# A change to a kernel

A Trainium2 kernel in Tile. Each change is traced through the code before it is run; then its result is given, and at the end why.

## The inputs

From the reference program:

~~~python
D_MODEL = 1024
BATCH = 1
SEQ = 1024
DEPTH = 2
GRID_W = 64
CTX_LEN = 256
HEAD_DIM = 64
N_GROUPS = 4
GROUP_W = D_MODEL // N_GROUPS
HEADS_A = GROUP_W // HEAD_DIM
KV_A = HEADS_A // 2
HEADS_B = GROUP_W // HEAD_DIM
KV_B = HEADS_B // 2
D_HYENA = GROUP_W
D_FNET = GROUP_W
FNET_GROUP_DIM = 64
FNET_GROUPS = D_FNET // FNET_GROUP_DIM
WINDOW = 128
BLOCK = 128
ROPE_THETA = 10000.0
HYENA_BANDS = 8
HYENA_EMB = 2 * HYENA_BANDS + 1
HYENA_HIDDEN = 64
HYENA_FAST_DECAY = 0.3
HYENA_SLOW_DECAY = 1.5
HYENA_TARGET = 1e-2
D_FF = ((8 * D_MODEL // 3 + 63) // 64) * 64
PROJ_SIZES = (HEADS_A * HEAD_DIM, KV_A * HEAD_DIM, KV_A * HEAD_DIM,
              HEADS_B * HEAD_DIM, KV_B * HEAD_DIM, KV_B * HEAD_DIM,
              3 * D_HYENA, D_FNET)
D_PROJ = sum(PROJ_SIZES)
DEEPNORM_ALPHA = (2 * DEPTH) ** 0.25
DEEPNORM_BETA = (8 * DEPTH) ** -0.25
LN_EPS = 1e-6
NEG_INF = -1e30
kernel_name = "hybrid_dit_parallel_groups"
~~~

The reference program's inputs, by name, type and shape:

~~~text
x: float32 [1, 1024, 1024]
c: float32 [1, 1024]
ctx: float32 [1, 256, 1024]
c_ctx: float32 [1024]
w_ada: float32 [2, 1024, 6144]
b_ada: float32 [2, 6144]
w_in: float32 [2, 1024, 2048]
sink_a: float32 [2, 4]
q_norm_g: float32 [2, 64]
k_norm_g: float32 [2, 64]
hy_conv_w: float32 [2, 3, 768]
hy_conv_b: float32 [2, 768]
hy_f_w1: float32 [2, 17, 64]
hy_f_b1: float32 [2, 64]
hy_f_freq: float32 [2, 64]
hy_f_w2: float32 [2, 64, 64]
hy_f_b2: float32 [2, 64]
hy_f_w3: float32 [2, 64, 512]
hy_skip: float32 [2, 256]
fnet_w: float32 [2, 256, 256]
fnet_b: float32 [2, 256]
out_norm_g: float32 [2, 1024]
w_out: float32 [2, 1024, 1024]
b_out: float32 [2, 1024]
ln1_g: float32 [2, 1024]
ln1_b: float32 [2, 1024]
ffn_w_up: float32 [2, 1024, 5504]
ffn_b_up: float32 [2, 5504]
ffn_conv_w: float32 [2, 3, 5504]
ffn_conv_b: float32 [2, 5504]
ffn_w_down: float32 [2, 2752, 1024]
ffn_b_down: float32 [2, 1024]
ln2_g: float32 [2, 1024]
ln2_b: float32 [2, 1024]
~~~

## The kernel

This version passes the check below. Parts that the changes do not touch are left out, as marked.

~~~python
import math
from contextlib import ExitStack
import numpy as np
import concourse.bass as bass
import concourse.bass_isa as bass_isa
import concourse.tile as tile
from concourse import mybir
from concourse._compat import with_exitstack
FT = mybir.dt.float32
FR = mybir.dt.float32r
F16 = mybir.dt.float16
BF = mybir.dt.bfloat16
I32 = mybir.dt.int32
AF = mybir.ActivationFunctionType
OP = mybir.AluOpType
AX = mybir.AxisListType
PSUM = bass.MemoryType.PSUM
DRAM = bass.MemoryType.DRAM
D = 1024
L = 1024
LC = 256
NX = 8
NCT = 2
NT = NX + NCT
DFF = 2752
NJ = 22
# ... lines 27 to 32 stand in the diff
class Kernel:
    def __init__(self, ctx, tc, a, dbg=None, upto=None):
        self.ctx, self.tc, self.nc, self.a = ctx, tc, tc.nc, a
        self.dbg = dbg or {}
        self.upto = upto
    def pool(self, name, es=None, bufs=1, space=None, side=None):
        kw = {} if space is None else {"space": space}
        if side:
            kw["side"] = side
        if space is not DRAM:
            kw["reuse_waits"] = "tile"
        return (es or self.ctx).enter_context(self.tc.tile_pool(name=name, bufs=bufs, **kw))
# ... lines 45 to 47 left out
    def pow2(self, bound, pool, name, least=2.0 ** -60, top=15):
# ... lines 49 to 52 left out
        nc.vector.tensor_scalar(t[:, 1], t[:, 2], least, 2.0 ** (1 - top), op0=OP.max, op1=OP.mult)
# ... lines 54 to 57 left out
    def split(self, hi, lo, src, scale, hi_eng="act", lo_eng="dve"):
        nc = self.nc
        if hi_eng == "act":
            nc.scalar.activation(hi, src, AF.Copy, scale=scale)
        else:
            nc.vector.tensor_scalar(hi, src, scale, None, op0=OP.mult)
        nc.vector.scalar_tensor_tensor(lo, src, scale, hi, op0=OP.mult, op1=OP.subtract)
    def consts(self):
# ... lines 66 to 69 left out
        self.identh = p.tile([128, 128], F16, name="identh")
# ... lines 71 to 79 left out
        self.mask = p.tile([128, 2, 128], BF, name="mask")
        nc.vector.tensor_scalar(self.mask, mk, -(2.0 ** 50), None, op0=OP.mult)
        self.bigi = p.tile([128, 128], BF, name="bigi")
        nc.vector.tensor_scalar(self.bigi, self.identf, 2.0 ** 50, None, op0=OP.mult)
        self.dram = self.pool("dram", space=DRAM)
# ... lines 85 to 89 left out
        self.sides = [("left", "right"), ("right", "left")]
# ... lines 91 to 93 left out
    def silu_c(self):
# ... lines 95 to 98 left out
        self.cs = p.tile([128, 8, 32], FT, name="cs")
        nc.vector.memset(self.cs, 0.0)
        for r in range(2):
# ... lines 102 to 108 stand in the diff
            nc.gpsimd.memset(bt, 0.0)
            src = a["b_ada"][l, g * 2048:(g + 1) * 2048].rearrange("(j n) -> j n", j=4)
# ... lines 111 to 117 stand in the diff
                    c = g * 2048 + i * 1024
                    nc.sync.dma_start(w, a["w_ada"][l, kt * 128:(kt + 1) * 128, c:c + 1024])
                    for j in range(2):
                        k = 2 * i + j
                        nc.tensor.matmul(ps[32 * k:32 * k + 32, :], self.cs[:, kt, :], w[:, j * 512:(j + 1) * 512],
                                         start=(kt == 0), stop=(kt == 7))
            row = sp.tile([128, 512], FT, name="adr", bufs=1)
            nc.vector.tensor_add(row, ps, bt)
# ... lines 126 to 132 stand in the diff
                dst = self.mod[l][:, r, g * 16:(g + 1) * 16].rearrange("p (j i) -> p i j", j=4)
                nc.vector.tensor_copy(dst, pt.rearrange("p i (j q) -> p i j q", j=4)[:, :, :, r])
        self.dump(f"mod{l}", self.mod[l])
# ... lines 136 to 145 left out
    def normed(self, xn, xt, sp, eng="dve"):
# ... lines 147 to 149 left out
        if eng == "dve":
            nc.vector.tensor_scalar(xn, xt, mu, r, op0=OP.subtract, op1=OP.mult)
        else:
            nc.vector.scalar_tensor_tensor(mv[:, 4:5], mu, -1.0, r, op0=OP.mult, op1=OP.mult)
            nc.scalar.activation(xn, xt, AF.Identity, scale=r, bias=mv[:, 4:5])
    def h_vectors(self, l, half):
        nc, sp = self.nc, self.cp
# ... lines 157 to 172 left out
    def make_h(self, xns, hh, hl, t0, v, r, tp, pp, tag="hps", bufs=2, eng="act"):
        nc = self.nc
        n = len(xns) * 128
        for kt in range(8):
            ps = pp.tile([128, 512], FT, name=tag, bufs=bufs)
            for i, xn in enumerate(xns):
# ... lines 179 to 181 left out
            nc.scalar.activation(hi, ps[:, :n], AF.Identity, scale=s, bias=b)
            tmp = tp.tile([128, 512], FT, name="htmp", bufs=2)
            if eng == "act":
                nc.scalar.activation(tmp[:, :n], ps[:, :n], AF.Identity, scale=s, bias=b)
            else:
                nc.vector.tensor_scalar(tmp[:, :n], ps[:, :n], s, b, op0=OP.mult, op1=OP.add)
            nc.gpsimd.tensor_tensor(hl[:, kt, t0:t0 + n], tmp[:, :n], hi, op=OP.subtract)
    def begin(self, l):
        self.p1 = ExitStack()
        side = self.sides[l][0]
        hp = self.pool("hp", self.p1, side=side)
        self.H = [hp.tile([128, 8, L + LC], F16, name=n) for n in ("hh", "hl")]
        self.mp = self.pool("mp", self.p1, space=PSUM, side=side)
    def start(self):
        nc = self.nc
        self.begin(0)
        self.bgp = self.pool("bgp", self.p2, bufs=3, space=PSUM, side=self.sides[0][1])
        with ExitStack() as es:
            xp = self.pool("nx", es, bufs=NT)
            tp = self.pool("nt", es, bufs=2)
            sp = self.pool("ns", es, bufs=4)
            xns = []
            def norm(t):
                xt = tp.tile([128, D], FT, name="xt", bufs=3)
                nc.sync.dma_start(xt, self.src(0, t))
                xn = xp.tile([128, D], FT, name="xn")
                self.normed(xn, xt, sp)
# ... lines 209 to 215 stand in the diff
            for t0, n, r in ((0, 4, 0), (4, 4, 0), (8, 2, 1)):
                self.make_h(xns[t0:t0 + n], *self.H, t0 * 128, self.hv[0], r, tp, self.mp, "zps", 3, "dve")
    def load_w(self, src, width, hl_pool, sp, name, kts=8, tag=None):
        nc = self.nc
        hi = hl_pool.tile([128, kts, width], F16, name=(tag or name) + "h")
        lo = hl_pool.tile([128, kts, width], F16, name=(tag or name) + "l")
# ... lines 222 to 225 left out
        for i in range(n):
# ... lines 227 to 229 left out
            raws.append(raw)
# ... lines 231 to 238 left out
        for i in range(n):
            s = slice(i * per, (i + 1) * per)
# ... lines 241 to 243 left out
    def run(self, out):
        for l in range(2):
            self.l = l
            self.p2 = ExitStack()
            if l == 0:
                self.start()
            else:
                self.bgp = self.pool("bgp", self.p2, bufs=3, space=PSUM, side=self.sides[l][1])
            self.project(l)
            self.attend(l)
            self.out_proj(l)
            self.ffn(l, out)
            if self.upto == l:
                self.p1.close()
                return
    def project(self, l):
        nc, a = self.nc, self.a
        A, B = self.sides[l]
        nt = NT if l == 0 else NX
        self.gain_vectors(l)
        d = self.dram
        self.qkv = [{n: d.tile([128] + s, F16, name=f"{n}{ch}{l}") for n, s in
                     (("qT", [4, nt * 128]), ("ql", [4, nt, 64]), ("kT", [2, NT * 128]), ("vh", [2, NT, 65]),
                      ("vl", [2, NT, 64]))} for ch in range(2)]
        self.oTd = [d.tile([128, 8, nt * 128], F16, name=f"oTd{i}{l}") for i in range(2)]
        x0d = d.tile([nt * 128, 256], FT, name=f"x0d{l}")
        self.zfd = [d.tile([128, 2, nt * 128], FT, name=f"zfd{i}{l}") for i in range(2)]
        self.asc = {}
        hh, hl = self.H
        v, hinv, hbound = self.hv
        with ExitStack() as eu:
            u = self.pool("bgu", eu, side=B).tile([128, nt, 256], FT, name="u")
            self.filter_spectrum(l)
            es = self.p1
            wh = self.pool("wh", es, bufs=2, side=A)
            sp = self.pool("ms", es, bufs=2, side=A)
            ef = es.enter_context(ExitStack())
            cp = self.pool("fmc", ef, side=A)
            tp = self.pool("fmt", ef, bufs=2, side=A)
            pp = self.mp
            cw = cp.tile([128, 6, 4], FT, name="cw")
            nc.sync.dma_start(cw, a["k_hycw"][l])
            toks = [(0, 512), (512, 512), (1024, 256)][:3 if nt > NX else 2]
            conv = {}
            def token_major(src, f, dst=None, dst_d=None):
                for t0 in range(0, nt, 4):
                    n = min(4, nt - t0)
                    ps = pp.tile([128, 4, 128], FT, name="ftp", bufs=1)
                    for i in range(n):
                        nc.tensor.transpose(ps[:, i, :], src[:, (t0 + i) * 128:(t0 + i + 1) * 128], self.identf)
                    if dst is not None:
                        nc.scalar.activation(dst[:, t0:t0 + n, f * 128:(f + 1) * 128], ps[:, :n], AF.Copy)
                    else:
                        o = tp.tile([128, 4, 128], FT, name="x0t")
                        nc.scalar.activation(o[:, :n], ps[:, :n], AF.Copy)
                        nc.sync.dma_start(dst_d[t0 * 128:(t0 + n) * 128, f * 128:(f + 1) * 128]
                                          .rearrange("(t p) c -> p t c", p=128), o[:, :n])
            for ch in (6, 5, 4, 7, 2, 3, 0, 1):
# ... lines 302 to 304 left out
                if ch < 4:
                    if ch == 2:
                        ef.close()
                        tp = self.pool("qkv", es, bufs=2, side=A)
                    zb = sp.tile([128, 1], FT, name="zb")
                    nc.vector.scalar_tensor_tensor(zb, self.wmax, 1024.0, hbound, op0=OP.mult, op1=OP.mult)
                    self.qkv_chunk(l, ch, hh, hl, whi, wlo, sc, zb, tp)
                    continue
                for g in range(2):
                    f = (ch - 4) * 2 + g
                    fs = slice(g * 128, (g + 1) * 128)
                    if ch < 7:
                        zs = cp.tile([128, nt * 128], FT, name="zs", bufs=2)
                    for t0, n in toks:
                        c = slice(t0, t0 + n)
                        ps = pp.tile([128, 512], FT, name="zps", bufs=3)
                        self.mm3(ps[:, :n], whi[:, :, fs], wlo[:, :, fs], hh[:, :, c], hl[:, :, c])
                        if ch == 7:
                            zh = tp.tile([128, 512], FR, name="zfh", bufs=1)[:, :n]
                            zl = tp.tile([128, 512], FR, name="zfl", bufs=1)[:, :n]
                            nc.scalar.activation(zh, ps[:, :n], AF.Copy, scale=sc)
                            nc.vector.scalar_tensor_tensor(zl, ps[:, :n], sc, zh.bitcast(FT),
                                                           op0=OP.mult, op1=OP.subtract)
                            nc.sync.dma_start(self.zfd[0][:, g, c], zh.bitcast(FT))
                            nc.sync.dma_start(self.zfd[1][:, g, c], zl.bitcast(FT))
                        else:
                            nc.scalar.activation(zs[:, c], ps[:, :n], AF.Copy, scale=sc)
                    if ch == 7:
                        continue
                    cv = cp.tile([128, nt * 128], FT, name="cv" if ch == 6 else "cx", bufs=2 if ch == 6 else 1)
                    conv[f] = cv
                    nc.scalar.activation(cv, zs, AF.Identity, scale=cw[:, f, 1:2], bias=cw[:, f, 3:4])
                    for t0, n in ((0, L), (L, LC))[:2 if nt > NX else 1]:
# ... lines 338 to 345 left out
                    elif ch == 4:
                        token_major(cv, g, dst_d=x0d)
            self.scores_scale(l)
            with self.tc.high_priority(offset=100000):
# ... lines 350 to 355 stand in the diff
        n = ah.shape[1]
        for kt in range(n):
            nc.tensor.matmul(ps, ah[:, kt], bh[:, kt], start=first and kt == 0, stop=False)
            nc.tensor.matmul(ps, ah[:, kt], bl[:, kt], start=False, stop=False)
            nc.tensor.matmul(ps, al[:, kt], bh[:, kt], start=False, stop=last and kt == n - 1)
    def qkv_chunk(self, l, ch, hh, hl, whi, wlo, sc, zb, tp):
        nc, a = self.nc, self.a
        g, kv = ch // 2, ch % 2
        p, dst, pp = self.cp, self.qkv[g], self.mp
        n = 2 if kv else 4
        w = n * 64
        nq = NT if l == 0 or kv else NX
# ... lines 368 to 377 left out
        S, self.asc[ch] = self.pow2(b, p, "s" + i, least=1.0, top=10)
        if kv:
            Sv, self.asc[ch + 4] = self.pow2(zb, p, "sv" + i, top=15)
        for t0 in range(0, nq, 4):
            m = min(4, nq - t0)
            blk = slice(t0 * 128, (t0 + m) * 128)
            T4 = tp.tile([128, n, 512], F16, name="T4")
            if kv:
                vh4 = tp.tile([128, 2, 4, 65], F16, name="vh4")
                vl4 = tp.tile([128, 2, 4, 64], F16, name="vl4")
                nc.gpsimd.memset(vh4[:, :, :, 64:65], 1.0)
            else:
                ql4 = tp.tile([128, 4, 4, 64], F16, name="ql4")
            for t in range(t0, t0 + m, 2):
                ps = pp.tile([128, 2, 256], FT, name="zps", bufs=3)
                for j in range(2):
                    c = slice((t + j) * 128, (t + j + 1) * 128)
                    self.mm3(ps[:, j], hh[:, :, c], hl[:, :, c], whi, wlo)
                z = tp.tile([128, 2, 256], FT, name="zt")
                nc.scalar.activation(z, ps, AF.Copy, scale=sc)
# ... lines 398 to 408 left out
                if t < NX:
# ... lines 410 to 423 left out
                pt = pp.tile([128, 2 * n, 128], F16, name="tps", bufs=1)
                for j in range(2):
                    s = src[:, j].rearrange("p (h e) -> p h e", e=64)
                    o = t - t0 + j
                    D2 = tp.tile([128, 4, 2, 64], F16, name="D2")[:, :n]
                    if kv:
                        nc.scalar.activation(D2[:, :, 0], s, AF.Copy, scale=S)
                        nc.vector.scalar_tensor_tensor(D2[:, :, 1], s, S, D2[:, :, 0], op0=OP.mult, op1=OP.subtract)
                        vv = z[:, j, 128:256].rearrange("p (h e) -> p h e", h=2)
                        self.split(vh4[:, :, o, 0:64], vl4[:, :, o], vv, Sv)
                    else:
                        nc.scalar.activation(D2, s[:, :, None, :].to_broadcast([128, 4, 2, 64]), AF.Copy, scale=S)
                        nc.vector.scalar_tensor_tensor(ql4[:, :, o], s, S, D2[:, :, 0], op0=OP.mult, op1=OP.subtract)
                    for h in range(n):
                        nc.tensor.transpose(pt[:, 2 * h + j], D2[:, h].rearrange("p a e -> p (a e)"), self.identh)
                nc.scalar.activation(T4[:, :, (t - t0) * 128:(t - t0 + 2) * 128],
                                     pt.rearrange("p (h j) d -> p h (j d)", h=n), AF.Copy)
            nc.sync.dma_start(dst["kT" if kv else "qT"][:, :, blk], T4[:, :, :m * 128])
            if kv:
                nc.sync.dma_start(dst["vh"][:, :, t0:t0 + m], vh4[:, :, :m])
                nc.sync.dma_start(dst["vl"][:, :, t0:t0 + m], vl4[:, :, :m])
            else:
                nc.sync.dma_start(dst["ql"][:, :, t0:t0 + m], ql4[:, :, :m])
    def scores_scale(self, l):
        nc, a, p = self.nc, self.a, self.cp
        self.al = []
        for g in range(2):
            al = p.tile([128, 4], FT, name=f"al{g}{l}")
            nc.vector.tensor_mul(al[:, 0:1], self.asc[2 * g], self.asc[2 * g + 1])
            nc.vector.tensor_scalar(al[:, 0:1], al[:, 0:1], 0.125, None, op0=OP.mult)
            nc.vector.reciprocal(al[:, 1:2], al[:, 0:1])
            nc.vector.tensor_scalar(al[:, 2:3], al[:, 1:2], 7.0, None, op0=OP.mult)
            self.al.append(al)
        self.sink = p.tile([128, 4], FT, name=f"sink{l}")
        nc.sync.dma_start(self.sink, bcast(a["sink_a"][l]))
        nc.vector.tensor_scalar(self.sink, self.sink, self.al[0][:, 1:2], None, op0=OP.mult)
    def attend(self, l):
        nc = self.nc
        A, B = self.sides[l]
        with ExitStack() as es:
            tp = self.pool("atm", es, bufs=2, side=A)
# ... lines 465 to 471 stand in the diff
            self.H2 = [h2.tile([128, 8, nt * 128], F16, name=n) for n in ("h2h", "h2l")]
            self.woe = ExitStack()
            self.load_wo(l, self.pool("wo", self.woe, side=B))
    def att_main(self, l, tp, pt, rest):
        nc, a = self.nc, self.a
        nq = NT if l == 0 else NX
        tgroups = ((0, 8), (8, 2))[:2 if nq > NX else 1]
        blocks = ((0, 4), (4, 4), (8, 2))[:3 if nq > NX else 2]
        units = {}
        og = {}
        def unit(ch, kv):
            s, d = {}, self.qkv[ch]
            for n, shape in (("qT", [128, 2, nq * 128]), ("kT", [128, NT * 128]), ("k2", [128, NT * 128]),
                             ("qlT", [128, 2, nq * 128]), ("ql", [128, 2, nq, 66]), ("vh", [128, NT, 65]),
                             ("vl", [128, NT, 64])):
                s[n] = tp.tile(shape, F16, name=n)
            hs = slice(2 * kv, 2 * kv + 2)
            nc.sync.dma_start(s["qT"], d["qT"][:, hs])
            nc.sync.dma_start(s["kT"], d["kT"][:, kv])
            nc.sync.dma_start(s["ql"][:, :, :, 0:64], d["ql"][:, hs])
            nc.sync.dma_start(s["k2"][0:64], d["kT"][0:64, kv])
            nc.gpsimd.memset(s["k2"][64:66], 8.0)
            nc.gpsimd.memset(s["k2"][64:65], 2.0 ** 15)
            nc.sync.dma_start(s["vh"], d["vh"][:, kv])
            nc.sync.dma_start(s["vl"], d["vl"][:, kv])
            s["es"] = tp.tile([128, nq, 2], FT, name="es")
            return s
        def top(ch, h):
            if h % 2 == 0:
                units[ch, h // 2] = unit(ch, h // 2)
            s, al, sink = units[ch, h // 2], self.al[ch], self.sink
            qT, kT, ql, qlT = s["qT"], s["kT"], s["ql"], s["qlT"]
            j = h % 2
            M = tp.tile([128, nq, 3], FT, name="M")
            nc.gpsimd.memset(M, -3e38)
            for t in range(nq):
                qb = qT[:, j, t * 128:(t + 1) * 128]
                if t >= NX:
                    parts = [(8, 10)]
                elif ch == 0:
                    parts = [(max(t - 1, 0), min(t + 2, NX)), (8, 10)]
                else:
                    parts = [(0, 4), (4, 8), (8, 10)]
                for i, (k0, k1) in enumerate(parts):
                    ps = pt.tile([128, 512], FT, name="mps", bufs=2)
                    n = (k1 - k0) * 128
                    masks = [(b, m) for b, m in ((t - 1, 1), (t + 1, 0)) if 0 <= b < NX] \
                        if ch == 0 and t < NX and i == 0 else []
                    nc.tensor.matmul(ps[:, :n], qb, kT[:, k0 * 128:k1 * 128], start=True, stop=not masks,
                                     skip_group_check=bool(masks))
                    for b, m in masks:
                        nc.tensor.matmul(ps[:, (b - k0) * 128:(b - k0 + 1) * 128], self.bigi, self.mask[:, m],
                                         start=False, stop=True, skip_group_check=True)
                    nc.vector.tensor_reduce(M[:, t, i:i + 1], ps[:, :n], axis=AX.X, op=OP.max)
            m = tp.tile([128, 3, nq], FT, name="mm")
            nc.vector.tensor_reduce(m[:, 0], M, axis=AX.X, op=OP.max)
            if ch == 0:
                nc.vector.tensor_scalar(m[:, 0], m[:, 0], sink[:, h:h + 1], None, op0=OP.max)
            nc.vector.tensor_scalar(m[:, 1], m[:, 0], al[:, 2:3], None, op0=OP.subtract)
            nc.vector.tensor_scalar(ql[:, j, :, 64], m[:, 1], -(2.0 ** -15), None, op0=OP.mult)
            nc.vector.scalar_tensor_tensor(m[:, 2], ql[:, j, :, 64], 2.0 ** 15, m[:, 1], op0=OP.mult, op1=OP.add)
            nc.vector.tensor_scalar(ql[:, j, :, 65], m[:, 2], -0.125, None, op0=OP.mult)
            if ch == 0:
                nc.vector.tensor_scalar(m[:, 0], ql[:, j, :, 64], 2.0 ** 15, sink[:, h:h + 1],
                                        op0=OP.mult, op1=OP.add)
# ... lines 537 to 591 stand in the diff
                nc.vector.reciprocal(d, d)
            else:
                nc.vector.reciprocal(d, po[:, :nb, 64])
            nc.vector.tensor_scalar(d, d, self.asc[2 * ch + 5], None, op0=OP.mult)
            if h == 0 and b0 == 0:
                og[ch] = tp.tile([128, nq, 256], FT, name="og", bufs=1)
# ... lines 598 to 621 stand in the diff
        gn = p.tile([128, 8], FT, name=f"gn{l}")
        nc.sync.dma_start(gn, a["k_ong"][l])
        b = p.tile([128, 2], FT, name=f"gnb{l}")
        nc.vector.tensor_reduce(b[:, 0:1], gn, axis=AX.X, op=OP.max, apply_absolute_value=True)
        nc.vector.tensor_scalar(b[:, 0:1], b[:, 0:1], 16.0, None, op0=OP.mult)
        self.allmax(b[:, 1:2], b[:, 0:1])
# ... lines 628 to 634 stand in the diff
            st = tp.tile([128, 6], FT, name="gst", bufs=2)
            nc.vector.bn_stats(st, o[:, t0 + t])
            nc.vector.bn_aggr(mv[:, t], st)
        ms = tp.tile([128, 2, 4], FT, name="gms", bufs=2)[:, :, :n]
        nc.vector.tensor_mul(ms[:, 0], mv[:, :, 0], mv[:, :, 0])
        nc.vector.scalar_tensor_tensor(ms[:, 0], ms[:, 0], EPS, mv[:, :, 1], op0=OP.add, op1=OP.add)
        nc.gpsimd.tensor_tensor(ms[:, 1], ms[:, 0], self.mhalf[:, :n], op=OP.pow)
        whole = hl is not None
        if not whole:
            hl = tp.tile([128, 2, 2, 512], F16, name="fin", bufs=2)
# ... lines 645 to 651 stand in the diff
                c0, c1, na = (0, L, NX) if t0 < NX else (L, L + LC, NCT)
                s0 = t0 if t0 < NX else t0 - NX
                dst = [hl[:, x, i, c0:c1].rearrange("p (d c) -> p c d", c=na)[:, s0:s0 + n] for x in range(2)]
            else:
                dst = [hl[:, x, i, :n * 128].rearrange("p (c d) -> p c d", c=n) for x in range(2)]
            gs = self.gn[:, 2 * g + i:2 * g + i + 1]
            nc.scalar.activation(dst[0], ps[:, :n], AF.Copy, scale=gs)
            nc.vector.scalar_tensor_tensor(dst[1], ps[:, :n], gs, dst[0], op0=OP.mult, op1=OP.subtract)
        if not whole:
            for x in range(2):
                nc.sync.dma_start(self.oTd[x][:, 2 * g:2 * g + 2, t0 * 128:(t0 + n) * 128], hl[:, x, :, :n * 128])
# ... lines 663 to 669 left out
    def load_wo(self, l, p):
        nc, a = self.nc, self.a
        self.wo = []
        for i in range(2):
# ... lines 674 to 676 left out
            self.wo.append((whi, wlo, sc))
    def out_proj(self, l):
        nc, a = self.nc, self.a
        A, B = self.sides[l]
        nt = NT if l == 0 else NX
        with ExitStack() as es:
            cp = self.pool("oc", es, side=A)
            sp = self.pool("os", es, bufs=4, side=A)
            tp = self.pool("ot", es, bufs=2, side=A)
            xp = self.pool("ox", es, bufs=5, side=A)
            pp = self.pool("opp", es, bufs=2, space=PSUM, side=A)
# ... lines 688 to 690 left out
            for r, g in enumerate(gate):
                t = cp.tile([128, D], FT, name=f"rgb{r}")
                nc.gpsimd.tensor_tensor(t, g, bt, op=OP.mult)
                gb.append(t)
# ... lines 695 to 700 left out
            for t0, n, r in ((0, 4, 0), (4, 4, 0), (8, 2, 1))[:3 if nt > NX else 2]:
                oh, ol = (tp.tile([128, 8, 512], F16, name=f"oT{i}") for i in range(2))
                for x, o in enumerate((oh, ol)):
                    nc.sync.dma_start(o[:, :, :n * 128], self.oTd[x][:, :, t0 * 128:(t0 + n) * 128])
                xns = []
                for t in range(n):
                    ps = pp.tile([128, 1024], FT, name="ops")
                    c = slice(t * 128, (t + 1) * 128)
# ... lines 709 to 722 left out
                    xns.append(xn)
                self.make_h(xns, *self.H2, t0 * 128, v, r, tp, pp)
        self.woe.close()
    def src(self, l, t):
        a = self.a
        if l == 0:
            return a["x"][t * 128:(t + 1) * 128] if t < NX else a["ctx"][(t - NX) * 128:(t - NX + 1) * 128]
        return self.xd[1][t * 128:(t + 1) * 128]
    def ffn(self, l, out):
        nc, a = self.nc, self.a
        A, B = self.sides[l]
        nt = NT if l == 0 else NX
        nn = nt * 128
        hh, hl = self.H2
        groups = [[21]] + [list(range(i, i + GRP)) for i in range(0, 21, GRP)]
        with ExitStack() as es:
            fp = self.pool("fa", es, side=A)
            acc = fp.tile([128, nt, D], FT, name="acc")
# ... lines 741 to 745 left out
            sp = self.pool("fs", es, bufs=4, side=A)
            gp = self.pool("fg", es, bufs=1, side=A)
            wd = self.pool("fwd", es, bufs=1, side=A)
            dp = self.pool("fdp", es, bufs=2, space=PSUM, side=A)
            eup = es.enter_context(ExitStack())
            wh = self.pool("fwh", eup, bufs=3, side=A)
            tp = self.pool("ft", eup, bufs=3, side=A)
            g3 = self.pool("fg3", eup, bufs=4, side=A)
            pp = self.pool("fp", eup, bufs=2, space=PSUM, side=A)
# ... lines 755 to 761 left out
            def up(col, src, early=False):
# ... lines 763 to 766 left out
                parts = [(pp.tile([128, 1024], FT, name="ux"), 0, L)]
                if nt > NX:
                    parts.append((pp.tile([128, 512], FT, name="uc"), L, LC))
                runs = [(ps[:, o:o + min(512, n)], t0 + o, min(512, n)) for ps, t0, n in parts for o in range(0, n, 512)]
                for rs in ([[r] for r in runs] if early else [runs]):
                    for kt in range(8):
                        for w, h, first, last in ((whi, hh, kt == 0, False), (whi, hl, False, False),
# ... lines 774 to 777 left out
                for ps, t0, n in parts:
                    d = u[:, t0:t0 + n]
                    nc.scalar.activation(d, ps[:, :n], AF.Identity, scale=ws[:, 1:2], bias=cb[:, col:col + 1])
# ... lines 781 to 787 left out
            def down(t, ps, half, grp, gh, gl, w):
                c = slice(t * 128, (t + 1) * 128)
                hc = slice(half * 512, (half + 1) * 512)
                for i, j in enumerate(grp):
# ... lines 792 to 796 left out
            for gi, grp in enumerate(groups):
# ... lines 798 to 900 left out
        tp = self.pool("hft", es, bufs=1, side=self.sides[self.l][1])
# ... lines 902 to 930 left out
                ps = pp.tile([128, 512], FT, name="bg")
# ... lines 932 to 949 left out
            ps = pp.tile([128, 512], FT, name="bg")[:, :256]
# ... lines 951 to 963 left out
        nc.gpsimd.tensor_tensor(lo, raw, hi.bitcast(FT), op=OP.subtract)
        return hi, lo
    def dft16(self, e, o, tp, eng=None):
# ... lines 967 to 978 left out
        V = new()
        tt(V[:, 0], w[:, 0], w[:, 1], add, eng)
        yield 0, V
        V = new()
        tt(V[:, 0], w[:, 0], w[:, 1], sub, eng)
        yield 8, V
        V = new()
# ... lines 986 to 991 left out
        V = new()
# ... lines 993 to 995 left out
        V = new()
# ... lines 997 to 1009 left out
        H = tp.tile([128, 2, 256], FT, name="dG")
# ... lines 1011 to 1014 left out
        for i, (u, v) in enumerate(((1, 7), (3, 5))):
            V = new()
# ... lines 1017 to 1019 left out
            V = new()
# ... lines 1021 to 1023 left out
    def rot(self, F, x, y, c1, c3, tp, flip=False):
        nc = self.nc
        t = tp.tile([128, 2, 256], FT, name="rt")
        nc.scalar.activation(t[:, 0], y, AF.Copy, scale=c3)
        nc.vector.scalar_tensor_tensor(F[:, 0], x, c1, t[:, 0], op0=OP.mult, op1=OP.add)
        nc.scalar.activation(t[:, 1], x if flip else y, AF.Copy, scale=c3 if flip else c1)
        if flip:
            nc.vector.scalar_tensor_tensor(F[:, 1], y, c1, t[:, 1], op0=OP.mult, op1=OP.subtract)
        else:
            nc.vector.scalar_tensor_tensor(F[:, 1], x, c3, t[:, 1], op0=OP.mult, op1=OP.subtract)
    def dft4(self, e, o, tp, eng=None):
        for c, op in ((0, OP.add), (2, OP.subtract)):
            V = tp.tile([128, 2, 256], FT, name="V", bufs=2)
            self.tt(V[:, 0], e[:, 0], e[:, 1], op, eng)
            yield c, V
        V = tp.tile([128, 2, 256], FT, name="V", bufs=2)
# ... lines 1040 to 1042 left out
    def fwd(self, v, real, M, sp, ps):
# ... lines 1044 to 1047 left out
        if real:
            nc.scalar.activation(hi[:, 1], v[:, 0], AF.Copy)
# ... lines 1050 to 1056 left out
        nc.scalar.activation(hi[:, 1:3], v, AF.Copy)
        nc.scalar.activation(hi[:, 0], v[:, 1], AF.Copy, scale=-1.0)
        nc.vector.tensor_sub(lo[:, 1:3], v, hi[:, 1:3].bitcast(FT))
        nc.scalar.activation(lo[:, 0], lo[:, 2].bitcast(FT), AF.Copy, scale=-1.0)
        n = 0
        for i, r in ((0, slice(1, 3)), (1, slice(0, 2))):
# ... lines 1063 to 1075 left out
    def filter_spectrum(self, l):
        nc, a = self.nc, self.a
        add, sub = OP.add, OP.subtract
        seqs = self.seqs[l]
        with ExitStack() as es:
            pp = self.bgp
            kp = self.pool("flk", es, side=self.sides[self.l][1])
            for s, na, c0, d0 in seqs:
                KN = kp.tile([128, na, 256], FT, name="KN")
                with ExitStack() as e2:
                    self.hyena_filter(l, na, c0, d0, KN, e2, pp)
                self.dump(f"kn{s}_{l}", KN)
                h = na // 2
                with ExitStack() as e2:
                    tp = self.pool("flt", e2, side=self.sides[self.l][1])
# ... lines 1091 to 1093 left out
                    for c, V in (self.dft16 if na == 16 else self.dft4)(KN, o, tp):
                        real = c in (0, h)
                        m = self.fft_matrix(tp, "M", a["k_mf"], c * (8 // h))
                        ps = pp.tile([128, 512], FT, name="bg")
                        self.fwd(V, real, m, tp, ps)
                        kf = tp.tile([128, 512], FT, name="kf", bufs=2)
                        nc.scalar.activation(kf, ps, AF.Copy, scale=(1.0 if real else 2.0) / (128 * na))
                        nc.sync.dma_start(self.KF[l, s][:, c], kf)
    def hyena(self, l, oc, x0d):
        nc, a = self.nc, self.a
        add, sub, mul = OP.add, OP.subtract, OP.mult
        tt = self.tt
        pp = self.bgp
        with ExitStack() as es:
            tp = self.pool("hyt", es, side=self.sides[self.l][1])
            for s, na, _, _ in self.seqs[l]:
                h = na // 2
                t0 = 0 if s == "x" else NX
                u = oc[:, t0:t0 + h]
                Q = tp.tile([128, h + 1, 2, 256], FT, name="Q")
                for c, V in (self.dft16 if na == 16 else self.dft4)(u, u, tp):
# ... lines 1115 to 1117 left out
                    ps = pp.tile([128, 2, 256], FT, name="bg")
# ... lines 1119 to 1129 left out
                    nc.scalar.activation(hi[:, 0:2], P, AF.Copy)
                    tt(lo[:, 0:2], P, hi[:, 0:2].bitcast(FT), sub)
                    if not real:
                        nc.scalar.activation(hi[:, 2], P[:, 0], AF.Copy, scale=-1.0)
                        nc.scalar.activation(lo[:, 2], lo[:, 0].bitcast(FT), AF.Copy, scale=-1.0)
                    qs = pp.tile([128, 2, 256], FT, name="bg")
                    self.inv(hi, lo, real, T, qs.rearrange("p a b -> p (a b)"))
                    n = 1 if real else 2
                    nc.scalar.activation(Q[:, c, :n], qs[:, :n], AF.Copy)
                y = oc[:, t0:t0 + h]
# ... lines 1140 to 1147 left out
                for i in range(0, h, 4):
                    n = min(4, h - i)
                    x0 = tp.tile([128, 4, 256], FT, name="ds")
                    nc.sync.dma_start(x0[:, :n], x0d[(t0 + i) * 128:(t0 + i + n) * 128].rearrange("(t p) c -> p t c", p=128))
# ... lines 1152 to 1158 stand in the diff
        add, sub, mul = OP.add, OP.subtract, OP.mult
        tt, st = self.tt, nc.vector.scalar_tensor_tensor
        R, I = Q[:, :, 0], Q[:, :, 1]
# ... lines 1162 to 1178 left out
        nc.scalar.activation(x[:, 1], F[:, 0], AF.Copy, scale=r)
        nc.scalar.activation(x[:, 3], F[:, 1], AF.Copy, scale=-r)
# ... lines 1181 to 1184 left out
        for i, (u, v) in enumerate(((1, 7), (3, 5))):
# ... lines 1186 to 1214 left out
    def fnet(self, l):
        nc, a = self.nc, self.a
        add, sub, mul = OP.add, OP.subtract, OP.mult
        tt, st = self.tt, nc.vector.scalar_tensor_tensor
        r = math.sqrt(0.5)
        nt = NT if l == 0 else NX
        pp = self.bgp
        with ExitStack() as es:
            wp = self.pool("fnw", es, side=self.sides[self.l][1])
# ... lines 1224 to 1232 left out
            for kt in range(2):
                ps = pp.tile([128, 512], FT, name="bg")
                for g in range(2):
                    h = slice(64 * g, 64 * g + 64)
                    for i in range(2):
                        nc.tensor.matmul(ps[h, i * 256:(i + 1) * 256], dc[h, i], fw[h, kt], start=True, stop=True)
                nc.scalar.activation(wh[:, kt], ps, AF.Copy)
                nc.vector.tensor_sub(wl[:, kt], ps, wh[:, kt].bitcast(FT))
            zfh = wp.tile([128, 2, nt * 128], FR, name="f1")
            zfl = wp.tile([128, 2, nt * 128], FR, name="f2")
            nc.sync.dma_start(zfh.bitcast(FT), self.zfd[0])
            nc.sync.dma_start(zfl.bitcast(FT), self.zfd[1])
            Y = wp.tile([128, nt, 2, 256], FT, name="Y")
            for t in range(nt):
                ps = pp.tile([128, 512], FT, name="bg")
                c = slice(t * 128, (t + 1) * 128)
# ... lines 1249 to 1253 left out
                nc.scalar.activation(Y[:, t].rearrange("p a b -> p (a b)"), ps, AF.Copy)
            od = wp.tile([128, nt, 256], FT, name="f1")
# ... lines 1256 to 1258 left out
            def slot(V, c, t0, na):
                hi = tp.tile([128, 2, 256], FR, name="fvh", bufs=2)
                lo = tp.tile([128, 2, 256], FR, name="fvl", bufs=2)
                nc.scalar.activation(hi, V, AF.Copy)
                tt(lo, V, hi.bitcast(FT), sub)
                MH, ML = self.fft_matrix(tp, "M", a["k_mn"], c * (8 // na))
                ps = pp.tile([128, 512], FT, name="bg")[:, :256]
# ... lines 1266 to 1270 left out
                st(od[:, t0 + c], ps, 1.0 / math.sqrt(na * 128 * 64), fb, op0=mul, op1=add)
            if nt > NX:
                for c, op in ((0, add), (1, sub)):
                    V = new()
                    tt(V, Y[:, 8], Y[:, 9], op)
                    slot(V, c, NX, NCT)
# ... lines 1277 to 1279 left out
            A, B, X, T = Z[:, 4:6], Z[:, 6:8], Z[:, 0:2], Z[:, 2:4]
            def quad(c0, c2, c4, c6):
                for c, op in ((c0, add), (c4, sub)):
                    V = new()
                    tt(V, A[:, 0], A[:, 1], op)
                    slot(V, c, 0, NX)
                for c, o1, o2 in ((c2, sub, add), (c6, add, sub)):
                    V = new()
                    tt(V[:, 0], B[:, 0, 0], B[:, 1, 1], o1)
                    tt(V[:, 1], B[:, 0, 1], B[:, 1, 0], o2)
                    slot(V, c, 0, NX)
# ... lines 1291 to 1296 left out
            nc.scalar.activation(T[:, 0], X[:, 0], AF.Copy, scale=r)
            nc.scalar.activation(T[:, 1, 0], X[:, 1, 1], AF.Copy, scale=-r)
            nc.scalar.activation(T[:, 1, 1], X[:, 1, 0], AF.Copy, scale=r)
# ... lines 1300 to 1303 left out
            tt(A[:, 1], T[:, 0], T[:, 1], add)
            tt(B[:, 1], T[:, 0], T[:, 1], sub)
            quad(1, 3, 5, 7)
# ... lines 1307 to 1313 stand in the diff
    f = np.float32
    k = {}
    k["k_ident"] = np.eye(128, dtype=f)
# ... lines 1317 to 1328 left out
    ph = (n[:, None, None] * (np.array(cs)[None, :, None] + 16 * n[None, None, :])) % 2048
    m = np.stack([np.cos(2 * np.pi * ph / 2048), -np.sin(2 * np.pi * ph / 2048)], 2)
# ... lines 1331 to 1340 left out
    for n_l in (L, LC):
# ... lines 1342 to 1347 left out
        zs.append(z.reshape(2, n_l, 17))
        e = np.exp((-tn[:, None] * deltas[None, :]).astype(np.float64)).astype(f)
        e[n_l] = 0.0
        dec.append(e.reshape(-1, 128, 256).transpose(1, 0, 2))
# ... lines 1352 to 1401 left out
~~~

## The check

Each version is built for the chip and then run in the instruction-level simulator with its race detector on. The run must end, and the outputs must be finite and agree with the reference within bounds. A version can fail by a data race, a semaphore race, a deadlock, NaN or inf, wrong values, a read of memory that it has not written, or a refusal by the build. The simulator fills memory that was never written with NaN and refuses most reads of bytes that still belong to an earlier tile. Tile gives a tile its slot at its first write; tiles of one tag take their slots in the order in which the code first writes them, while other ready work may be reordered; a deadlock over slots is found when the kernel is built.

## Change 1, to the kernel above

~~~diff
--- before.py
+++ after.py
@@ -27,6 +27,8 @@
 ALPHA = 4.0 ** 0.25
 EPS = 1e-6
 GRP = 3
+RING = 16
+DEPTH = 6
 PI2 = (6.28125, 0.0019350051879882812, 3.0199159819566527e-07)
 def bcast(ap, n=128):
     return bass.AP(tensor=ap.tensor, offset=ap.offset, ap=[[0, n]] + [list(d) for d in ap.ap])
@@ -102,7 +104,7 @@
             nc.scalar.activation(self.cs[:, :, r], cr[:, r], AF.Silu)
         self.mod = [p.tile([128, 2, 48], FT, name=f"mod{l}") for l in range(2)]
         self.modd = [self.dram.tile([2, 6 * D], FT, name=f"modd{l}") for l in range(2)]
-    def adaln(self, l, groups, sp):
+    def adaln(self, l, groups, sp, pp, tag):
         nc, a = self.nc, self.a
         for g in groups:
             bt = sp.tile([128, 512], FT, name="adb", bufs=1)
@@ -111,7 +113,7 @@
             for j in range(4):
                 for r in range(2):
                     nc.sync.dma_start(bt[32 * j + r:32 * j + r + 1, :], src[j:j + 1, :])
-            ps = self.bgp.tile([128, 512], FT, name="bg")
+            ps = pp.tile([128, 512], FT, name=tag)
             for kt in range(8):
                 for i in range(2):
                     w = self.raw(None)
@@ -126,7 +128,7 @@
             for j in range(4):
                 nc.sync.dma_start(self.modd[l][:, g * 2048 + j * 512:g * 2048 + (j + 1) * 512],
                                   row[32 * j:32 * j + 2, :])
-            pt = self.bgp.tile([128, 4, 128], FT, name="bg")
+            pt = pp.tile([128, 4, 128], FT, name=tag)
             for i in range(4):
                 nc.tensor.transpose(pt[:, i, :], row[:, i * 128:(i + 1) * 128], self.identf)
             for r in range(2):
@@ -209,7 +211,7 @@
                 xns.append(xn)
             for t in range(4):
                 norm(t)
-            self.adaln(0, (0,), tp)
+            self.adaln(0, (0,), tp, self.bgp, "bg")
             self.hv = self.h_vectors(0, 0)
             for t in range(4, NT):
                 norm(t)
@@ -350,6 +352,7 @@
                 self.hyena(l, u, x0d)
         with self.tc.high_priority(offset=100000):
             self.fnet(l)
+        self.p2.close()
         self.p1.close()
     def mm3(self, ps, ah, al, bh, bl, first=True, last=True):
         nc = self.nc
@@ -465,7 +468,6 @@
             pt = self.pool("atp", es, space=PSUM, side=A)
             rest = [(0, 1), (0, 2), (1, 0), (1, 1), (1, 2)] if l == 0 else []
             self.att_main(l, tp, pt, rest)
-            self.p2.close()
             self.h2e = ExitStack()
             nt = NT if l == 0 else NX
             h2 = self.pool("h2p", self.h2e, side=B)
@@ -537,55 +539,54 @@
                 nc.vector.scalar_tensor_tensor(m[:, 0], ql[:, j, :, 65], 8.0, m[:, 0], op0=OP.mult, op1=OP.add)
                 nc.scalar.activation(s["es"][:, :, j], m[:, 0], AF.Exp, scale=al[:, 0:1])
             for t0, n in tgroups:
-                ps = self.bgp.tile([128, 8, 128], F16, name="bg")
+                ps = pt.tile([128, 8, 128], F16, name="po", bufs=2)
                 for i in range(n):
                     nc.tensor.transpose(ps[:66, i], ql[:, j, t0 + i, :], self.identh)
                 nc.scalar.activation(qlT[0:66, j, t0 * 128:(t0 + n) * 128], ps[:66, :n].rearrange("p a b -> p (a b)"),
                                      AF.Copy)
-        def scores(ch, h, b0):
+        def keys_of(ch, b0):
+            if b0 == 8:
+                return [(8, 8, 10), (9, 8, 10)]
+            if ch == 1:
+                return [(k, b0, b0 + 4) for k in range(NT)]
+            return [(k, max(b0, k - 1), min(b0 + 4, k + 2)) for k in range(max(0, b0 - 1), min(NX, b0 + 5))] + \
+                [(8, b0, b0 + 4), (9, b0, b0 + 4)]
+        def scores(ch, h, b0, i, k, q0, q1):
             s, j = units[ch, h // 2], h % 2
-            if b0 == 8:
-                keys = [(8, 8, 10), (9, 8, 10)]
-            elif ch == 0:
-                keys = [(k, max(b0, k - 1), min(b0 + 4, k + 2)) for k in range(max(0, b0 - 1), min(NX, b0 + 5))]
-                keys += [(8, b0, b0 + 4), (9, b0, b0 + 4)]
+            ph = tp.tile([128, 512], F16, name="ph", bufs=RING)
+            pl = tp.tile([128, 512], F16, name="pl", bufs=RING)
+            ps = pt.tile([128, 512], FT, name="sps", bufs=3)
+            c = slice((q0 - b0) * 128, (q1 - b0) * 128)
+            masks = [(b, m) for b, m in ((k - 1, 1), (k + 1, 0)) if q0 <= b < q1] if ch == 0 and k < NX else []
+            kb = slice(k * 128, (k + 1) * 128)
+            qs = slice(q0 * 128, q1 * 128)
+            nc.tensor.matmul(ps[:, c], s["kT"][:, kb], s["qT"][:, j, qs], start=True, stop=False,
+                             skip_group_check=bool(masks))
+            nc.tensor.matmul(ps[:, c], s["k2"][0:66, kb], s["qlT"][0:66, j, qs], start=False,
+                             stop=not masks, skip_group_check=bool(masks))
+            for b, m in masks:
+                nc.tensor.matmul(ps[:, (b - b0) * 128:(b - b0 + 1) * 128], self.bigi, self.mask[:, m],
+                                 start=False, stop=True, skip_group_check=True)
+            p32 = tp.tile([128, 512], FT, name="p32", bufs=6)[:, c]
+            nc.scalar.activation(p32, ps[:, c], AF.Exp, scale=self.al[ch][:, 0:1])
+            if i % 2:
+                nc.scalar.activation(ph[:, c], p32, AF.Copy)
             else:
-                keys = [(k, b0, b0 + 4) for k in range(NT)]
-            slot = {}
-            for i, (k, q0, q1) in enumerate(keys):
-                ph = tp.tile([128, 512], F16, name="ph", bufs=19)
-                pl = tp.tile([128, 512], F16, name="pl", bufs=19)
-                slot[k] = (ph, pl, q0, q1)
-                ps = pt.tile([128, 512], FT, name="sps", bufs=2)
-                c = slice((q0 - b0) * 128, (q1 - b0) * 128)
-                masks = [(b, m) for b, m in ((k - 1, 1), (k + 1, 0)) if q0 <= b < q1] if ch == 0 and k < NX else []
-                kb = slice(k * 128, (k + 1) * 128)
-                qs = slice(q0 * 128, q1 * 128)
-                nc.tensor.matmul(ps[:, c], s["kT"][:, kb], s["qT"][:, j, qs], start=True, stop=False,
-                                 skip_group_check=bool(masks))
-                nc.tensor.matmul(ps[:, c], s["k2"][0:66, kb], s["qlT"][0:66, j, qs], start=False,
-                                 stop=not masks, skip_group_check=bool(masks))
-                for b, m in masks:
-                    nc.tensor.matmul(ps[:, (b - b0) * 128:(b - b0 + 1) * 128], self.bigi, self.mask[:, m],
-                                     start=False, stop=True, skip_group_check=True)
-                p32 = tp.tile([128, 512], FT, name="p32", bufs=3)[:, c]
-                nc.scalar.activation(p32, ps[:, c], AF.Exp, scale=self.al[ch][:, 0:1])
-                if i % 2:
-                    nc.scalar.activation(ph[:, c], p32, AF.Copy)
-                else:
-                    nc.vector.tensor_copy(ph[:, c], p32)
-                (nc.vector if i % 4 == 3 else nc.gpsimd).tensor_tensor(pl[:, c], p32, ph[:, c], op=OP.subtract)
-            return slot
-        def output(ch, h, b0, nb, slot):
+                nc.vector.tensor_copy(ph[:, c], p32)
+            (nc.vector if i % 4 == 3 else nc.gpsimd).tensor_tensor(pl[:, c], p32, ph[:, c], op=OP.subtract)
+            return ph, pl
+        def output(po, ch, h, b0, nb, keys, i, ph, pl):
             s = units[ch, h // 2]
-            po = pt.tile([128, 4, 128], FT, name="po", bufs=1)
-            for b in range(nb):
-                ks = [k for k in slot if slot[k][2] <= b0 + b < slot[k][3]]
-                for n, k in enumerate(ks):
-                    ph, pl = (x[:, b * 128:(b + 1) * 128] for x in slot[k][:2])
-                    nc.tensor.matmul(po[:, b, 0:65], ph, s["vh"][:, k, :], start=(n == 0), stop=False)
-                    nc.tensor.matmul(po[:, b, 0:64], ph, s["vl"][:, k, :], start=False, stop=False)
-                    nc.tensor.matmul(po[:, b, 0:65], pl, s["vh"][:, k, :], start=False, stop=(n == len(ks) - 1))
+            k, q0, q1 = keys[i]
+            for b in range(q0 - b0, q1 - b0):
+                ks = [x for x, y, z in keys if y <= b0 + b < z]
+                f, e = i == 0 and b == q0 - b0, k == ks[-1]
+                x, y = ph[:, b * 128:(b + 1) * 128], pl[:, b * 128:(b + 1) * 128]
+                nc.tensor.matmul(po[:, b, 0:65], x, s["vh"][:, k, :], start=f, stop=False, skip_group_check=True)
+                nc.tensor.matmul(po[:, b, 0:64], x, s["vl"][:, k, :], start=False, stop=False, skip_group_check=True)
+                nc.tensor.matmul(po[:, b, 0:65], y, s["vh"][:, k, :], start=False, stop=e, skip_group_check=True)
+        def done(po, ch, h, b0, nb):
+            s = units[ch, h // 2]
             d = tp.tile([128, 4], FT, name="den")[:, :nb]
             if ch == 0:
                 nc.vector.tensor_add(d, po[:, :nb, 64], s["es"][:, b0:b0 + nb, h % 2])
@@ -598,24 +599,34 @@
             nc.vector.tensor_mul(og[ch][:, b0:b0 + nb, h * 64:(h + 1) * 64], po[:, :nb, 0:64],
                                  d[:, :, None].to_broadcast([128, nb, 64]))
             if h == 3:
-                self.finish(l, ch, og[ch], b0, nb, tp)
+                self.finish(l, ch, og[ch], b0, nb, tp, pt, "po")
                 if b0 + nb == nq:
                     self.dump(f"og{ch}_{l}", og[ch])
         jobs = [(ch, h) for ch in (1, 0) for h in range(4)]
         top(*jobs[0])
-        pend = None
-        for i, (ch, h) in enumerate(jobs):
-            if i + 1 < len(jobs):
-                top(*jobs[i + 1])
+        queue = []
+        def drain(n):
+            while len(queue) > n:
+                blk, i, ph, pl = queue.pop(0)
+                ch, h, b0, nb, keys = blk[1:]
+                if i == 0:
+                    blk[0] = pt.tile([128, 4, 128], FT, name="po", bufs=2)
+                output(*blk, i, ph, pl)
+                if i == len(keys) - 1:
+                    done(*blk[:5])
+        for n, (ch, h) in enumerate(jobs):
+            if n + 1 < len(jobs):
+                top(*jobs[n + 1])
             if rest:
-                self.adaln(rest[0][0], (rest[0][1],), tp)
+                self.adaln(rest[0][0], (rest[0][1],), tp, pt, "ada")
                 rest = rest[1:]
             for b0, nb in blocks:
-                slot = scores(ch, h, b0)
-                if pend:
-                    output(*pend)
-                pend = (ch, h, b0, nb, slot)
-        output(*pend)
+                keys = keys_of(ch, b0)
+                blk = [None, ch, h, b0, nb, keys]
+                for i, (k, q0, q1) in enumerate(keys):
+                    queue.append((blk, i) + scores(ch, h, b0, i, k, q0, q1))
+                    drain(DEPTH)
+        drain(0)
     def gain_vectors(self, l):
         nc, a = self.nc, self.a
         p = self.cp
@@ -628,7 +639,7 @@
         S, self.oinv = self.pow2(b[:, 1:2], p, f"gnp{l}")
         nc.vector.tensor_scalar(gn, gn, S, None, op0=OP.mult)
         self.gn = gn
-    def finish(self, l, g, o, t0, n, tp, hl=None):
+    def finish(self, l, g, o, t0, n, tp, pp, tag, hl=None):
         nc = self.nc
         mv = tp.tile([128, 4, 2], FT, name="gmv", bufs=2)[:, :n]
         for t in range(n):
@@ -645,7 +656,7 @@
         for t in range(n):
             nc.vector.tensor_scalar(o[:, t0 + t], o[:, t0 + t], ms[:, 1, t:t + 1], None, op0=OP.mult)
         for i in range(2):
-            ps = self.bgp.tile([128, 4, 128], FT, name="bg")
+            ps = pp.tile([128, 4, 128], FT, name=tag, bufs=3 if tag == "bg" else 2)
             for t in range(n):
                 nc.tensor.transpose(ps[:, t], o[:, t0 + t, i * 128:(i + 1) * 128], self.identf)
             if whole:
@@ -1152,7 +1163,7 @@
                     tt(y[:, i:i + n], y[:, i:i + n], x0[:, :n], mul, nc.gpsimd)
             self.dump(f"oc_{l}", oc)
             for t0 in range(0, NT if l == 0 else NX, 4):
-                self.finish(l, 2, oc, t0, min(4, (NT if l == 0 else NX) - t0), tp)
+                self.finish(l, 2, oc, t0, min(4, (NT if l == 0 else NX) - t0), tp, pp, "bg")
     def idft16(self, y, Q, tp, eng=None):
         nc = self.nc
         r, c1, c3 = math.sqrt(0.5), math.cos(math.pi / 8), math.cos(3 * math.pi / 8)
@@ -1307,7 +1318,7 @@
             self.dump(f"od_{l}", od)
             hl = tp.tile([128, 2, 2, nt * 128], F16, name="fin", bufs=1)
             for t0 in range(0, nt, 4):
-                self.finish(l, 3, od, t0, min(4, nt - t0), tp, hl)
+                self.finish(l, 3, od, t0, min(4, nt - t0), tp, pp, "bg", hl)
             for x in range(2):
                 nc.sync.dma_start(self.oTd[x][:, 6:8], hl[:, x])
 def host_consts():
~~~

### Trace

1. Hunks in order.
 - New globals `RING = 16`, `DEPTH = 6`.
 - `adaln` takes `pp, tag`; its two PSUM tiles `ps` and `pt` use them. `start` passes `self.bgp, "bg"`.
 - `project` now ends with `self.p2.close()` before `self.p1.close()`; `attend` loses that close.
 - `top` moves its F16 transpose tile from `bg` to `pt` tag `po`, `bufs=2`.
 - `scores` becomes one key per call: rings `ph`/`pl` go 19 to 16, `sps` 2 to 3, `p32` 3 to 6. `keys_of` is split out.
 - `output` becomes one key per call, with `start` only on the first matmul of a block; `done` holds the old tail.
 - A `queue` with `drain(DEPTH)` replaces `pend`; `adaln` in attention uses tag `ada`.
 - `finish` takes `pp, tag`; hyena and fnet pass `pp, "bg"`.

2. PSUM space. Is there room in `atp`? The pool helper has `bufs=1` by default. `mps` 2 × [128,512] FT = 2 banks; `sps` 3; `po` 2 (the F16 [128,8,128] is 2048 bytes, the FT [128,4,128] is 2048 bytes); `ada`, with no `bufs`, 1. The sum is 8 banks of 2 KiB, the whole PSUM by the Trainium skill's PSUM page. In layer 1 `rest` is empty, so 7. The other PSUM pools must be gone: `mp` sits in `p1` and `bgp` in `p2`, and both are now closed at the end of `project`. The printed `mp` tags (`zps` 3, `ftp` 1, `tps` 1) plus `bgp` 3 already made 8, so no other PSUM pool can be open. It fits exactly.

3. SBUF space in `atm`. `ph` and `pl` are 1024 bytes per partition: 6 slots fewer, minus 6144 bytes. `p32` is 2048 bytes: 3 more, plus 6144 bytes. The net is 0, and no other SBUF tag changes.

4. Does anything still use `bgp` after its close? In the printed attention path, `top`, `adaln` and `finish` were the users, and all three now take `pt`. `gain_vectors` runs in `project`; `load_wo` ran after the close before the change as well. Hyena and fnet run before the new close with `pp = self.bgp`. The stacks: `bgp` is on side B and `mp` on side A, so closing `p2` first does not cross `p1` on one side. Any other content of `p2` would be in lines left out. `atp` now covers the former `bgp` banks, so its first writes wait for hyena and fnet tiles; those never wait for attention, so the waits run one way only.

5. `adaln` with one `ada` slot: `ps` is accumulated and read by `nc.vector.tensor_add(row, ps, bt)`; `pt` is first written by transposes that read `row`. The second tile therefore needs the first one's release, whose last reader precedes it anyway. `pt` is released by the `tensor_copy` pairs before the next call. No cycle.

6. Argument shapes. `blk = [None, ch, h, b0, nb, keys]`; `ch, h, b0, nb, keys = blk[1:]` takes five values. `output(*blk, i, ph, pl)` gives nine arguments for `(po, ch, h, b0, nb, keys, i, ph, pl)`. `done(*blk[:5])` gives `po, ch, h, b0, nb`. A queue entry is `(blk, i) + (ph, pl)`, four items. `finish(l, 3, od, t0, ..., tp, pp, "bg", hl)` matches the new signature, and its `bg` count of 3 equals the pool's own 3. In `drain`, `i` and `n` are local.

7. The accumulation. Does one `start` per block leave other columns adding onto stale data? Take ch=0, b0=4: keys are k=3 (q 4..5), 4 (4..6), 5 (4..7), 6 (5..8), 7 (6..8), 8 and 9 (4..8).
 - First trip i=0: b=0 only, `f` true, writing `po[:, 0, 0:65]`. By the PSUM page, `first_mm` clears the bits of the whole 2 KiB bank over the quadrants written; 128 outputs cover all four.
 - i=1: b=0 adds; b=1 has `start=False`, the bit is clear, so it overwrites and sets it. The `vl` matmul adds on 0:64, and `pl` adds on 0:65.
 - Middle, i=3 (k=6): b=3 gets its first write, an overwrite. Last, i=6 (k=9): `e` is true for each b.
 The page names this idiom for groups with disjoint columns, and the columns b·128..b·128+64 are disjoint. For ch=1, i=0 covers b=0..3 and `f` holds at b=0 alone; a second `start` would have destroyed sums, and there is none. For b0=8, b is 0..1 and nb=2.

8. Could a later column's matmul be scheduled ahead of the start? For ch=1, i=0, b=1 reads the same `ph` as b=0, so both become ready together and b=0 comes first in the code. For i=1, `ph` comes from ScalarE while i=0 uses VectorE, so i=1 could have its data earlier. In ch=0, b0=4, i=1, b=1 overlaps no column of i=0. Dependencies here are tracked at bank level and two TensorE instructions on one tile keep queue order; the page adds that matmuls complete in program order. So the clear precedes.

9. Reads of `po`. `done` reads `po[:, :nb, 64]` and `po[:, :nb, 0:64]`. Both are written for every b<nb, since keys 8 and 9 span the block. Columns 65..127 are unwritten and unread. `ph[:, b*128:...]` is read only for b in q0-b0..q1-b0, the written slice `c`. `skip_group_check=True` is on all three matmuls, so the missing per-column start should not trip the group check.

10. Slots of `po`: can two slots deadlock? At the layer 0 `top` call inside job n+1, the queue holds 6 entries: 2 of block b0=8 and 4 of b0=4. One `po` tile, A, is open. Next in tag order come two `top` tiles, then the b0=8 tile. If the second `top` tile has to take A's slot, it waits for A's four remaining outputs. Their `ph`/`pl` come from scores earlier in the code, and A needs no further `po` tile, so those matmuls are ready work that can go ahead of the transposes. A then closes in `done`. For h=3, `finish` tiles are written after A's last read and before the next block opens. In layer 1, ch=0 has 7 keys, so A has one done and six pending: the same case with one `top` tile.

11. Ring depth: `queue` reaches 7 before `drain(6)` pops, so 7 `ph` and `pl` tiles are live against 16. Units have 2 slots: unit (0,0) is made at n=3 and replaces (1,0). Job (1,1)'s last outputs drained during job (1,2), so no reader of (1,0) follows in the code. `og` has one slot: `og[0]` appears in `done` of (0,0), after the FIFO has finished block b0=8 of (1,3) with its `finish`. `drain(0)` ends the rest.

12. Engines: the pow, copy and subtract engines are unchanged, in `scores` GpSimd touches only SBUF `p32`, `ph` and `pl`, and each narrow PSUM write is still a TensorE transpose. Nothing new here.

13. Weighing. No certain fault was met. The riskiest access is the single-start accumulation in `output`; it closes on `f, e = i == 0 and b == q0 - b0, ...` with the bank-wide clear. Second is the two-slot `po` tag, closed by A's pending outputs depending only on earlier scores. The exact 8-bank fit leaves no margin but does not overflow. The forecast is that the version passes; what remains is the unseen content of `p2` and slot scheduling.

Verdict before the run: it passes the check (chance of passing: 77 in 100).

### Result

The version passed the check.

## Why change 1 passed

A near version produced NaN or inf:

~~~text
NonfiniteError: den_5558 has 6 nonfinite elements, 1.171875%
~~~

From that version to this one (the hunks that bear on the fault; 9 others are left out):

~~~diff
--- before.py
+++ after.py
@@ -581,5 +581,5 @@
             for b in range(q0 - b0, q1 - b0):
                 ks = [x for x, y, z in keys if y <= b0 + b < z]
-                f, e = k == ks[0], k == ks[-1]
+                f, e = i == 0 and b == q0 - b0, k == ks[-1]
                 x, y = ph[:, b * 128:(b + 1) * 128], pl[:, b * 128:(b + 1) * 128]
                 nc.tensor.matmul(po[:, b, 0:65], x, s["vh"][:, k, :], start=f, stop=False, skip_group_check=True)
~~~

The easiest place to break was the interleaving of up to four open sums in one PSUM bank of `po`. The PSUM page decides it: a starting matmul clears the written-bits of the whole 2 KiB bank over its quadrants, and a later matmul overwrites where the bit is clear. `f, e = i == 0 and b == q0 - b0, k == ks[-1]` gives one start per block; other columns find clear bits, overwrite once, then add. The old kernel also started per column, but finished each `b` before the next start.

The near version had `f = k == ks[0]`. For ch=0, b0=4, the start of column 1 at k=4, of column 2 at k=5 and of column 3 at k=6 each clear the other columns' bits. Column 0 finally keeps only keys 8 and 9; column 2 keeps 7, 8 and 9. For ch=1, columns 0 to 2 of the blocks b0=0 and b0=4 lose key 0.

`den_5558` is the `d` tile, and 6 of 512 elements is 1.171875%. Likely the surviving F16 weights had underflowed to zero where the dominant key was lost, so `reciprocal` gave inf; the message names neither the block nor the instruction. The 9 other hunks are left out as not bearing on the fault, so they cannot be checked here.

The trace in hindsight. The forecast was right. Step 7 decided it: it traced trips i=0, 1, 3 and 6 of ch=0, b0=4 and said of ch=1 that "a second `start` would have destroyed sums", which is the near version's fault. Recounts hold: 2 + 3 + 2 + 1 = 8 banks; 6144 bytes freed and 6144 added; 7 live ring tiles against 16; 4 pending outputs at layer 0 and 6 at layer 1. Step 8 (scheduler order within `po`), step 10 (slot order) and step 4 (content of `p2`) rested partly on builder behaviour or left-out lines. The pass settles those three doubts for this build and simulator run; the chip was not run.

To carry over. When a reordering interleaves accumulation groups that share one PSUM bank and quadrant, check that only the first matmul issued there has `start=True` (or, on trn2, that the region was memset to 0 first and no matmul has it), and that every other group uses disjoint columns.
